# A change to a kernel

A Trainium2 kernel in raw Bass. Each change is traced through the code before it is run; then its result is given, and at the end why.

## The inputs

From the reference program:

~~~python
D_MODEL = 1024
BATCH = 1
SEQ = 512
DEPTH = 2
HEAD_DIM = 64
A_HEADS = 8
A_KV_HEADS = 2
B_GROUPS = ((128, 1), (512, 4), (2048, 16))
B_HEADS_PER_GROUP = 4
B_HEADS = len(B_GROUPS) * B_HEADS_PER_GROUP
GRID_W = 64
ROPE_THETA = 10000.0
Q_BLOCK = 128
N_EXPERTS = 16
N_GROUPS = 4
EXPERTS_PER_GROUP = N_EXPERTS // N_GROUPS
TOP_K = 2
D_EXPERT = 256
LN_EPS = 1e-5
RMS_EPS = 1e-6
DN_ALPHA = (2.0 * DEPTH) ** 0.25
DN_BETA = (8.0 * DEPTH) ** -0.25
A_Q = A_HEADS * HEAD_DIM
A_KV = A_KV_HEADS * HEAD_DIM
B_W = B_HEADS * HEAD_DIM
B_OUT = B_HEADS_PER_GROUP * HEAD_DIM
N_IN = A_Q + 2 * A_KV + 3 * B_W + 2 * D_MODEL
IN_SPLITS = (A_Q, A_Q + A_KV, A_Q + 2 * A_KV, A_Q + 2 * A_KV + B_W,
             A_Q + 2 * A_KV + 2 * B_W, A_Q + 2 * A_KV + 3 * B_W)
EPS = 1e-6
D_FF = 4 * D_MODEL
N_EVEN = (DEPTH + 1) // 2
N_ODD = DEPTH // 2
CHUNK = 128
BLOCK_Q = 128
REL_BUCKETS = 32
REL_MAX_DIST = 128
N_BIAS_HEADS = 8
SSD_D_INNER = D_MODEL
SSD_HEAD_DIM = 64
SSD_GROUPS = 4
def setup_inputs(seed=0):
    out = dict(first_inputs(seed))
    for name, value in second_inputs(seed + 1).items():
        if name != "x":
            out[name + "_2"] = value
    return out
def setup_inputs(seed=0):
    import zlib
    import numpy as np
    out = dict(_drawn_inputs(seed))
    spreads = {}
    factors = {'b_ada': 3.191,
     'q_norm_g': 8.0,
     'k_norm_g': 21.918,
     'router_bias': 2.669,
     'e_conv_b_2': 5.899,
     'e_D_2': 16.072,
     'o_sinks_2': 8.0}
    for name, (base, spread) in spreads.items():
        noise = np.random.default_rng([zlib.crc32(name.encode()), seed]).standard_normal(out[name].shape)
        drawn = base * np.exp(spread * noise) if base else spread * noise
        out[name] = jnp.asarray(drawn.astype(out[name].dtype))
    for name, factor in factors.items():
        out[name] = (out[name] * factor).astype(out[name].dtype)
    return out
~~~

## The kernel

This version passes the check below. Parts that the changes do not touch are left out, as marked.

~~~python
import itertools
import math
from contextlib import ExitStack, contextmanager
import numpy as np
import concourse.bass as bass
from concourse import mybir
F32 = mybir.dt.float32
F32R = mybir.dt.float32r
ALU = mybir.AluOpType
ACT = mybir.ActivationFunctionType
AX = mybir.AxisListType.X
P = 128
S = 512
NT = S // P
D = 1024
KD = D // P
DEPTH = 2
HD = 64
# ... lines 19 to 37 left out
class Link:
    def __init__(self, eng, sem):
        self.eng, self.sem, self.n, self.base = eng, sem, 0, 0
    def __call__(self, ins):
        self.n += 1
        ins.then_inc(self.sem, 1)
        self.eng.wait_ge(self.sem, self.base + self.n)
@contextmanager
def stage(nc, names):
    nc.reset_free_semaphores(sorted(nc.free_semaphores))
    with ExitStack() as c:
        sems = [c.enter_context(nc.semaphore(fresh(n))) for n in names.split()]
        with nc.Block() as block:
            yield (block, *sems)
        nums = sorted(s.num for s in sems)
# ... lines 53 to 68 left out
def warm_up(k, pe, bank, n=12):
    for _ in range(n):
        pe.matmul(k.ps[:, bank, 0:P], k.ident[:], k.ident[:], start=True, stop=True)
class Weights:
    NAMES = "half0_landed half1_landed high_done low_done half_read"
    def __init__(self, k, sems):
        self.k = k
        self.landed, (self.high, self.low, self.read) = sems[0:2], sems[2:5]
    def load(self, sp, u, i, pairs):
        sp.wait_ge(self.low, 2 * u + i + 1)
        for dst, src in pairs:
# ... lines 80 to 86 left out
    def split_low(self, pool, u, i, words=HALF):
        pool.wait_ge(self.high, 2 * u + i + 1)
        self.k.nc.gpsimd.tensor_tensor(self.k.parts[1][:, i, 0:words], self.k.ring[:, i, 0:words],
                                       self.k.parts[0][:, i, 0:words].bitcast(F32), ALU.subtract).then_inc(self.low, 1)
# ... lines 91 to 169 left out
        self.ps = c.enter_context(nc.psum_tensor("ps", [P, 8, 512], F32))
# ... lines 171 to 199 left out
def start_up(k, x_source, w, sums):
    nc, A = k.nc, k.A
    with ExitStack() as c:
        craw = c.enter_context(nc.sbuf_tensor(fresh("craw"), [P, 2, KD], F32))
        slots = c.enter_context(nc.sbuf_tensor(fresh("first_slots"), [P, 4, KD, 512], F32))
        acc = c.enter_context(nc.sbuf_tensor(fresh("first_acc"), [P, 4, 512], F32))
        block, in_landed, x_landed, *landed, cond_done, acc_done, stored, step = c.enter_context(
            stage(nc, "in_landed x_landed w0 w1 w2 w3 cond_done acc_done stored step"))
        @block.sync
        def _(sp):
# ... lines 210 to 215 left out
            for i in range(4):
                sp.wait_ge(acc_done, i + 1)
                sp.dma_start(sums[:, 512 * i:512 * (i + 1)], acc[:, i, :]).then_inc(stored, 16)
            sp.wait_ge(stored, 64)
# ... lines 220 to 225 left out
        def _(dve):
# ... lines 227 to 229 left out
            for i in range(4):
# ... lines 231 to 233 left out
                for q in range(1, KD):
                    ins = V.scalar_tensor_tensor(a, slots[:, i, q, :], k.cond[:, 0, q:q + 1], a, ALU.mult, ALU.add)
                    if q < KD - 1:
                        link(ins)
                ins.then_inc(acc_done, 1)
class SideModulation:
    NAMES = "side0_landed side1_landed side0_stored side1_stored side_sum side_step"
    def __init__(self, k, c, sems, which, w, dst):
        self.k, self.which, self.w, self.dst = k, which, w, dst
        self.landed, self.stored, (self.sum, self.step) = sems[0:2], sems[2:4], sems[4:6]
        self.slots = c.enter_context(k.nc.sbuf_tensor(fresh("side_slots"), [P, 2, KD, P], F32))
        self.acc = c.enter_context(k.nc.sbuf_tensor(fresh("side_acc"), [P, 2, P], F32))
    def start(self, dve):
        dve.nop().then_inc(self.sum, 2)
        for i in range(2):
            dve.nop().then_inc(self.stored[i], 16)
# ... lines 250 to 252 left out
    def work(self, dve, s, i, round_):
        V, slot = self.k.nc.vector, self.slots[:, i]
# ... lines 255 to 257 left out
        dve.wait_ge(self.stored[i], 16 * round_ + 16)
        V.tensor_reduce(self.acc[:, i, :], slot.rearrange("p k n -> p n k"), AX, ALU.add).then_inc(self.sum, 1)
    def store(self, eng, s, i):
        eng.wait_ge(self.sum, s + 3)
        eng.dma_start(self.dst(s, i), self.acc[:, i, :]).then_inc(self.stored[i], 16)
    def end(self, eng, n):
        for i in range(2):
            eng.wait_ge(self.stored[i], 16 * (n // 2) + 16)
class SideColumns:
    NAMES = "cols0_landed cols1_landed cols0_stored cols1_stored cols_sum cols_step"
    def __init__(self, k, c, sems, which, width=SIDE):
        self.k, self.which, self.width = k, which, width
        self.landed, self.stored, (self.sum, self.step) = sems[0:2], sems[2:4], sems[4:6]
        self.slots = c.enter_context(k.nc.sbuf_tensor(fresh("cols_slots"), [P, 2, KD, width], F32))
        self.acc = c.enter_context(k.nc.sbuf_tensor(fresh("cols_acc"), [P, 2, width], F32))
    def start(self, dve):
        dve.nop().then_inc(self.sum, 2)
        for i in range(2):
            dve.nop().then_inc(self.stored[i], 16)
    def load(self, sp, s, i, src):
        sp.wait_ge(self.sum, s + 1)
        sp.dma_start(self.slots[:, i], src).then_inc(self.landed[i], 16)
    def work(self, dve, s, i, round_):
        V, slot, acc, cond = self.k.nc.vector, self.slots[:, i], self.acc[:, i, :], self.k.cond[:, self.which, :]
        dve.wait_ge(self.landed[i], 16 * round_ + 16)
        dve.wait_ge(self.stored[i], 16 * round_ + 16)
        V.tensor_scalar(acc, slot[:, 0, :], cond[:, 0:1], None, ALU.mult).then_inc(self.step, 1)
        for q in range(1, KD):
            dve.wait_ge(self.step, 7 * s + q)
            ins = V.scalar_tensor_tensor(acc, slot[:, q, :], cond[:, q:q + 1], acc, ALU.mult, ALU.add)
            ins.then_inc(self.sum if q == KD - 1 else self.step, 1)
    def store(self, eng, s, i, dst):
        eng.wait_ge(self.sum, s + 3)
        eng.dma_start(dst, self.acc[:, i, :]).then_inc(self.stored[i], 16)
    def end(self, eng, n):
        for i in range(2):
            eng.wait_ge(self.stored[i], 16 * (n // 2) + 16)
class ModulationTail:
    NAMES = "b_landed sums_landed ones_done b_done sum_done mod_done"
    def __init__(self, k, c, sems, sums, b, n, out, plus_one, gains):
        sb = lambda n_, s: c.enter_context(k.nc.sbuf_tensor(fresh(n_), s, F32))
        self.k, self.sums, self.b, self.n, self.out, self.plus_one, self.gains = k, sums, b, n, out, plus_one, gains
        self.b_landed, self.landed, self.ones_done, self.b_done, self.sum_done, self.mod_done = sems
        self.acc, self.raw, self.ones, self.bcol = sb("sums", [P, n, P]), sb("braw", [n + 16, P]), sb("ones_m", [P, 1]), sb("bcol", [P, n + 16])
        self.nr = n + (16 if gains is not None else 0)
    def load(self, sp):
        n = self.n
        sp.dma_start(self.acc[:], self.sums).then_inc(self.landed, 16)
        sp.dma_start(self.raw[0:n, :], self.b.rearrange("(j p) -> j p", p=P)).then_inc(self.b_landed, 16)
        if self.gains is not None:
            sp.dma_start(self.raw[n:n + 16, :], self.gains.rearrange("g (k p) -> (g k) p", p=P)).then_inc(self.b_landed, 16)
        sp.wait_ge(self.landed, 16)
    def add_up(self, pe):
        k, nr = self.k, self.nr
        pe.wait_ge(self.b_landed, 16 if self.gains is None else 32)
        pe.transpose(k.ps[:, 7, 0:nr], self.raw[0:nr, :], k.ident[0:nr, 0:nr]).then_inc(self.b_done, 1)
        pe.wait_ge(self.landed, 16)
        pe.wait_ge(self.ones_done, 1)
        for j in range(self.n):
            mm = pe.matmul(k.ps[:, 6, j:j + 1], self.acc[:, j, :], self.ones[:], start=True, stop=True)
        mm.then_inc(self.sum_done, 1)
    def start(self, dve):
        self.k.nc.vector.memset(self.ones[:], 1.0).then_inc(self.ones_done, 1)
    def finish(self, dve, link):
        V, k, n, nr, bcol, out = self.k.nc.vector, self.k, self.n, self.nr, self.bcol, self.out
        dve.wait_ge(self.b_done, 1)
        link(V.tensor_copy(bcol[:, 0:nr], k.ps[:, 7, 0:nr]))
        for a in self.plus_one:
            link(V.tensor_scalar(bcol[:, a:a + KD], bcol[:, a:a + KD], 1.0, None, ALU.add))
        dve.wait_ge(self.sum_done, 1)
        link(V.tensor_tensor(out[:, 0:n], k.ps[:, 6, 0:n], bcol[:, 0:n], ALU.add))
        if self.gains is not None:
            link(V.tensor_tensor(out[:, 8:24], out[:, 8:24], bcol[:, n:n + 16], ALU.mult))
        dve.nop().then_inc(self.mod_done, 1)
def norm_to_hT(k, out, rms, eps, scale, shift, affine=None, store=None, src=None, mod=None):
    nc = k.nc
    src = k.x if src is None else src
    rounds = 1 if affine is None or store is not None else 2
    with ExitStack() as c:
        sb = lambda n, s: c.enter_context(nc.sbuf_tensor(fresh(n), s, F32))
        xn = k.ring[:].rearrange("p b n -> p (b n)").rearrange("p (t d) -> p t d", t=NT)
# ... lines 339 to 346 stand in the diff
        def _(sp):
            if tail is not None:
                tail.load(sp)
            if affine is not None:
                for i in range(2):
                    sp.dma_start(gb[:, i, :], bcast(affine[i], 0, P)).then_inc(gb_landed, 16)
                sp.wait_ge(gb_landed, 32)
            if store is not None:
                for t in range(NT):
                    sp.wait_ge(x_done, t + 1)
                    sp.dma_start(store[t], src[:, t, :]).then_inc(stored, 16)
                sp.wait_ge(stored, 16 * NT)
        @block.vector
        def _(dve):
            link = Link(dve, step)
            V = nc.vector
            def statistics(r, t):
                V.bn_stats(st[:, t, 0, :], src[:, t, 0:512])
                link(V.bn_stats(st[:, t, 1, :], src[:, t, 512:D]))
                link(V.bn_aggr(mv[:, t, :], st[:, t, :, :].rearrange("p a b -> p (a b)")))
                v = tmp[:, r, t:t + 1]
                var = mv[:, t, 1:2]
                if rms:
                    link(V.tensor_tensor(v, mv[:, t, 0:1], mv[:, t, 0:1], ALU.mult))
                    link(V.tensor_tensor(v, v, var, ALU.add))
                    var = v
                V.tensor_scalar(v, var, eps, None, ALU.add).then_inc(var_done, 1)
            def invert(r, t):
                dve.wait_ge(root_done, r * NT + t + 1)
                f = rstd[:, r, t:t + 1]
                if rms:
                    V.reciprocal(f, f).then_inc(factors, 1)
                else:
                    link(V.reciprocal(f, f))
                    V.scalar_tensor_tensor(nb[:, r, t:t + 1], mv[:, t, 0:1], -1.0, f, ALU.mult, ALU.mult).then_inc(factors, 1)
            def affine_rows(t):
                dve.wait_ge(normed, t + 1)
                x = src[:, t, :]
                link(V.tensor_tensor(x, x, gb[:, 0, :], ALU.mult))
                ins = V.tensor_tensor(x, x, gb[:, 1, :], ALU.add)
                if store is not None:
                    ins.then_inc(x_done, 1)
                else:
                    link(ins)
            if tail is not None:
                tail.start(dve)
            for r in range(rounds):
                for t in range(NT):
                    if r == 1:
                        affine_rows(t)
                    statistics(r, t)
                    if t >= 1:
                        invert(r, t - 1)
                invert(r, NT - 1)
                if r == 0 and affine is not None:
                    dve.wait_ge(gb_landed, 32)
            if store is not None:
                for t in range(NT):
                    affine_rows(t)
# ... lines 406 to 423 stand in the diff
                act.wait_ge(factors, r * NT + t + 1)
                dst = xn[:, t, :] if r == rounds - 1 and store is None else src[:, t, :]
                if rms:
                    ins = nc.scalar.activation(dst, src[:, t, :], ACT.Copy, scale=rstd[:, r, t:t + 1])
                else:
                    ins = nc.scalar.activation(dst, src[:, t, :], ACT.Identity, scale=rstd[:, r, t:t + 1], bias=nb[:, r, t:t + 1])
                ins.then_inc(normed, 1)
            for r in range(rounds):
                for t in range(NT):
                    act.wait_ge(var_done, r * NT + t + 1)
                    nc.scalar.activation(rstd[:, r, t:t + 1], tmp[:, r, t:t + 1], ACT.Sqrt).then_inc(root_done, 1)
                    if t >= 1:
                        normalise(r, t - 1)
                normalise(r, NT - 1)
# ... lines 438 to 456 stand in the diff
        def _(pe):
            if store is None:
                def transposes(t, qs):
                    pe.wait_ge(normed, (rounds - 1) * NT + t + 1)
                    for q in qs:
                        mm = pe.transpose(k.ps[:, q, t * P:(t + 1) * P], xn[:, t, q * P:(q + 1) * P], k.ident[:])
                        if t == NT - 1:
                            mm.then_inc(t_done, 1)
                if tail is None:
                    for t in range(NT):
                        transposes(t, range(KD))
                else:
                    for t in range(NT):
                        if t == 2:
                            tail.add_up(pe)
                        transposes(t, range(6))
                    pe.wait_ge(tail.mod_done, 1)
                    for t in range(NT):
                        transposes(t, (6, 7))
def in_projection(k, w, hT, T, w_side, side_out):
    nc = k.nc
    plan = [(0, 512, "qa"), (512, 512, "kva v0")] + [(C_QKD + 512 * i, 512, "qkd") for i in range(3)] + [(C_VD + 256, 512, "vc")]
    plan += [(C_GATE + 512 * i, 512, "gate") for i in range(4)]
    with ExitStack() as c:
        v0c = T["v0c"]
        block, *sems, free_act, free_dve, step = c.enter_context(
            stage(nc, f"{Weights.NAMES} {SideModulation.NAMES} free_act free_dve step"))
        W = Weights(k, sems[0:5])
        side = SideModulation(k, c, sems[5:], 0, lambda s, i: w_side(s), lambda s, i: side_out(s))
        ST = 6 * KD
        side_tiles = lambda u: range(ST * u // len(plan), ST * (u + 1) // len(plan))
        @block.sync
        def _(sp):
            for u, (c0, n, kind) in enumerate(plan):
                for i in range(2):
                    if kind in ("qkd", "gate"):
                        W.load(sp, u, i, [(W.raw(i, KD, 256), w[:, :, c0 + 256 * i:c0 + 256 * (i + 1)])])
                    elif kind == "kva v0":
                        v, ks = W.raw(i, KD // 2, n), slice(4 * i, 4 * i + 4)
                        W.load(sp, u, i, [(v[:, :, 0:256], w[:, ks, c0:c0 + 256]), (v[:, :, 256:512], w[:, ks, C_VD:C_VD + 256])])
                    else:
                        W.load(sp, u, i, [(W.raw(i, KD // 2, n), w[:, 4 * i:4 * i + 4, c0:c0 + n])])
                for s in side_tiles(u):
                    side.load(sp, s, s % 2)
        @block.tensor
        def _(pe):
            W.start_read(pe)
            for u, (c0, n, kind) in enumerate(plan):
                if u >= 2:
                    pe.wait_ge(free_act, u - 1)
                    pe.wait_ge(free_dve, u - 1)
                if kind in ("qkd", "gate"):
                    feature_unit(k, pe, W, hT, u, u % 2)
                else:
                    token_unit(k, pe, W, hT, u, u % 2, n)
        @block.gpsimd
        def _(pool):
            W.start_low(pool)
            for u in range(len(plan)):
                for i in range(2):
                    W.split_low(pool, u, i)
        @block.scalar
        def _(act):
            for u in range(len(plan) + 1):
                if u < len(plan):
                    for i in range(2):
                        W.split_high(act, u, i, 16 * u + (32 if u else 16))
                v, kind, b = u - 1, plan[u - 1][2], (u - 1) % 2
                if u == 0:
                    for s in side_tiles(u):
                        side.store(act, s, s % 2)
                    continue
                W.done(act, v, 0 if kind == "qkd" else 1)
                for j in range(4 if kind == "gate" else 2):
                    p = k.ps[:, 4 * b + j, :]
                    if kind == "gate":
                        last = nc.scalar.activation(T["gates"][:, 4 * (v - 6) + j, :], p, ACT.Sigmoid)
                    elif kind == "qkd":
                        dst, p, mul = qkd_dst(T, 4 * (v - 2) + j, p)
                        last = nc.scalar.activation(dst, p, ACT.Copy, scale=mul)
# ... lines 537 to 582 left out
        dst, mul = T["q0T"][:, m, :], HD ** -0.5
    elif m < 6:
        dst, mul = T["qcT"][:, m - 2, :], HD ** -0.5
    elif m < 8:
        dst, mul = T["k0T"][:, m - 6, REACH:REACH + S], 1.0
    else:
        dst, mul = T["kcT"][:, m - 8, :], 1.0
    if m % 6 < 2:
        p = p.rearrange("p (r i) -> p i r", r=CLS)
        dst = dst.rearrange("p (i r) -> p i r", r=CLS)
    return dst, p, mul
def rope_qk(k, gq, gk, T, mod):
    nc = k.nc
    NH = A_HEADS + A_KV
    with ExitStack() as c:
# ... lines 598 to 606 left out
        block, in_landed, sq_done, ms_done, root_done, ro_done, t_done, out_a, step, *sems = c.enter_context(
            stage(nc, f"in_landed sq_done ms_done root_done ro_done t_done out_a step {ModulationTail.NAMES}"))
        tail = ModulationTail(k, c, sems, *mod)
# ... lines 610 to 617 left out
        def _(act):
# ... lines 619 to 623 left out
            nc.scalar.activation(ms[:], ms[:], ACT.Sqrt).then_inc(root_done, 1)
            for q in range(3, 6):
                act.wait_ge(t_done, q + 1)
# ... lines 627 to 631 left out
        def _(dve):
# ... lines 633 to 637 left out
            dve.wait_ge(root_done, 1)
# ... lines 639 to 641 left out
            for t in range(NT):
# ... lines 643 to 653 left out
                link(nc.vector.tensor_tensor(po[:, :, :, 0], po[:, :, :, 0], t1[:], ALU.subtract))
# ... lines 655 to 661 left out
            for q in range(3):
                dve.wait_ge(t_done, q + 1)
# ... lines 664 to 666 left out
        def _(pe):
            tail.add_up(pe)
            for t in range(NT):
                pe.wait_ge(ro_done, t + 1)
                for q in range(6):
                    src = ro[:, t, 2 * q:2 * q + 2, :] if q < 4 else k2[:, t, 2 * (q - 4):2 * (q - 4) + 2, :]
                    mm = pe.transpose(k.ps[:, q, t * P:(t + 1) * P], src.rearrange("p h d -> p (h d)"), k.ident[:])
                    if t == NT - 1:
                        mm.then_inc(t_done, 1)
def attention(k, units, loads=()):
    nc = k.nc
    with ExitStack() as c:
# ... lines 679 to 681 left out
        bank = (0, 1, 6, 7)
# ... lines 683 to 686 left out
        block, s_ready, max_done, exp_done, t_ready, t_out, o_ready, o_out, step, moved = c.enter_context(
            stage(nc, "s_ready max_done exp_done t_ready t_out o_ready o_out step moved"))
# ... lines 689 to 724 left out
        def _(act):
            for i in range(N):
# ... lines 727 to 731 left out
                src = k.ps[:, bank[i % 4], 0:W(i)] if u.get("bias") is None else sc[:, i % 2, 0:W(i)]
                l = u["l"] if u.get("l") is not None else ls[:, i % 4:i % 4 + 1]
                if u.get("sink") is not None:
                    nc.scalar.activation(es[:, i % 4:i % 4 + 1], u["sink"], ACT.Exp, bias=nm[:, i % 4:i % 4 + 1])
                nc.scalar.activation(pr[:, i % 4, 0:W(i)], src, ACT.Exp, bias=nm[:, i % 4:i % 4 + 1],
                                     accum_out=l).then_inc(exp_done, 1)
        @block.vector
        def _(dve):
            link = Link(dve, step)
            for ahead in range(N + 3):
                i = ahead
                if i < N:
# ... lines 744 to 749 left out
                    if u.get("bias") is None:
                        nc.vector.tensor_reduce(n, s, AX, ALU.max, negate=True).then_inc(max_done, 1)
                    else:
# ... lines 753 to 755 left out
                        link(nc.vector.tensor_tensor_reduce(sc[:, i % 2, 0:W(i)], s, u["bias"], 1.0, 2 * NEG, ALU.add, ALU.max, m))
# ... lines 757 to 780 left out
def combine_groups(k, T, rows):
# ... lines 782 to 784 left out
    with ExitStack() as c:
        sb = lambda n, s: c.enter_context(nc.sbuf_tensor(fresh(n), s, F32))
        U0 = sb("U0c", [P, CLS, BG, HD + 2])
        M = sb("Mx", [P, 16])
# ... lines 789 to 791 left out
        block, moved, f_in, f_done, ob_done, t_done, out_act, step, row_done, row_out = c.enter_context(
            stage(nc, "moved f_in f_done ob_done t_done out_act step row_done row_out"))
        U = [U0[:].rearrange("p t h d -> p (t h) d"), T["U1"][:].rearrange("p t h d -> p (t h) d"),
# ... lines 795 to 802 left out
        def _(dve):
# ... lines 804 to 810 left out
            for g in range(3):
                ins = nc.vector.tensor_tensor(f[:, g, :], U[g][:, :, HD + 1], M[:], ALU.subtract)
            ins.then_inc(f_in, 1)
# ... lines 814 to 825 left out
            for q in range(6):
                dve.wait_ge(out_act, q + 1)
                link(nc.vector.tensor_tensor(T["oT"][1][:, q, :], k.ps[:, q, :], T["oT"][0][:, q, :].bitcast(F32), ALU.subtract))
        @block.scalar
        def _(act):
            act.wait_ge(f_in, 1)
            nc.scalar.activation(f[:], f[:], ACT.Exp).then_inc(f_done, 1)
            for q in range(6):
                act.wait_ge(t_done, q + 1)
# ... lines 835 to 837 left out
        def _(pe):
# ... lines 839 to 845 left out
            for q in range(4):
                for t in range(NT):
                    mm = pe.transpose(k.ps[:, q, t * P:(t + 1) * P], T["oa"][:, t, q * P:(q + 1) * P], k.ident[:])
                mm.then_inc(t_done, 1)
            pe.wait_ge(ob_done, 1)
            for q in range(2):
# ... lines 852 to 854 left out
                mm.then_inc(t_done, 1)
def branches(k, wa, wb, wo, T, grow, w_side, side_out):
    nc = k.nc
    with ExitStack() as c:
        tmp = c.enter_context(nc.sbuf_tensor(fresh("tmp_b"), [P, 2, 2, S], F32))
        mT = pair_of(nc, c, "merged", [P, KD, S])
        block, *sems, pair_out, merged, res_out, step = c.enter_context(
            stage(nc, f"{Weights.NAMES} {SideColumns.NAMES} pair_out merged res_out step"))
        W = Weights(k, sems[0:5])
        side = SideColumns(k, c, sems[5:], 1)
# ... lines 865 to 909 left out
        def _(dve):
# ... lines 911 to 913 left out
            for m in range(KD):
# ... lines 915 to 922 left out
                V.tensor_tensor(mT[1][:, m, :], t1, mT[0][:, m, :].bitcast(F32), ALU.subtract).then_inc(merged, 1)
# ... lines 924 to 946 left out
def moe(k, l, hT, wg, wu, wd, grow):
    nc = k.nc
    G = N_EXP // EPG
    U = BlockUnits()
    with ExitStack() as c:
# ... lines 952 to 954 left out
        rb, before = sb("rb", [P, N_EXP]), sb("before_sb", [P, 4, 4])
# ... lines 956 to 968 left out
        xb, ex = sb("x_block", [P, 2, D]), sb("x_exact", [P, KD, P])
# ... lines 970 to 983 left out
        (block, in_landed, pk_landed, w_split, ones_done, logit, score, score_t, mask_done, ranked, rows_done, of_done,
         raw0, raw1, raw2, raw3, x0_landed, x1_landed, high, low_dve, low_pool, unit_read, t_done, ex_done, xs_done,
         sg_done, act_done, at_done, ah_done, al_done, y_done, y0_stored, y1_stored, step) = c.enter_context(
            stage(nc, "in_landed pk_landed w_split ones_done logit score score_t mask_done ranked rows_done of_done "
                      "raw0 raw1 raw2 raw3 x0_landed x1_landed high low_dve low_pool unit_read t_done ex_done xs_done "
# ... lines 989 to 997 left out
        def _(sp):
# ... lines 999 to 1010 left out
            def x_rows(b):
                if b >= 2:
                    sp.wait_ge(t_done, b - 1)
# ... lines 1014 to 1034 left out
        def _(pool):
# ... lines 1036 to 1039 left out
            for b in range(NB):
# ... lines 1041 to 1044 left out
                nc.gpsimd.tensor_tensor(part(1, s), raw(s), part(0, s).bitcast(F32), ALU.subtract).then_inc(low_pool, 1)
# ... lines 1046 to 1054 left out
        def _(pe):
# ... lines 1056 to 1072 left out
            def to_features(b):
# ... lines 1074 to 1079 left out
                mm.then_inc(t_done, 1)
# ... lines 1081 to 1128 left out
        def _(act):
# ... lines 1130 to 1135 left out
            def exact(b):
                act.wait_ge(t_done, b + 1)
                if b >= 1:
                    act.wait_ge(xs_done, b)
                for q in range(KD):
                    last = nc.scalar.activation(ex[:, q, :], k.ps[:, 2 + q // 4, (q % 4) * P:(q % 4 + 1) * P], ACT.Identity,
                                                scale=pk[:, 1, q:q + 1], bias=pk[:, 0, q:q + 1])
# ... lines 1143 to 1148 left out
            exact(0)
            for b in range(NB + 1):
                v = b - 1
                if b + 1 < NB:
                    exact(b + 1)
# ... lines 1154 to 1173 left out
        def _(dve):
# ... lines 1175 to 1179 left out
            V.tensor_tensor(wp[1][:], wr[:], wp[0][:].bitcast(F32), ALU.subtract).then_inc(w_split, 1)
# ... lines 1181 to 1213 left out
            fit = ex[0:1].rearrange("p k n -> p (k n)")[:, 0:NB * N_EXP].rearrange("p (b e) -> p b e", e=N_EXP)
# ... lines 1215 to 1223 left out
            link(V.tensor_tensor(pick[:, 0, :], total[:], pick[:, 1, :], ALU.subtract))
# ... lines 1225 to 1227 left out
            link(V.tensor_tensor(mask, mask, slot[:], ALU.subtract))
# ... lines 1229 to 1232 left out
            def split_low(s):
# ... lines 1234 to 1236 left out
                V.tensor_tensor(part(1, s), raw(s), part(0, s).bitcast(F32), ALU.subtract).then_inc(low_dve, 1)
            def split_x(b):
# ... lines 1239 to 1242 left out
                link(V.tensor_copy(hi[:], ex[:]))
                V.tensor_tensor(lo[:], ex[:], hi[:].bitcast(F32), ALU.subtract).then_inc(xs_done, 1)
# ... lines 1245 to 1252 left out
            for b in range(NB + 1):
# ... lines 1254 to 1259 left out
                if v >= 0:
                    dve.wait_ge(ah_done, v + 1)
                    hi, lo = (aT[v % 2][a][:].rearrange("p f n -> p (f n)") for a in range(2))
                    V.tensor_tensor(lo, k.ps[:, 4, 256 * (v % 2):256 * (v % 2 + 1)], hi.bitcast(F32), ALU.subtract).then_inc(al_done, 1)
# ... lines 1264 to 1275 left out
def first_layer(k, l, last_store):
# ... lines 1277 to 1279 left out
    with ExitStack() as c:
        sb = lambda n, s: c.enter_context(nc.sbuf_tensor(fresh(n), s, F32))
        g1, g2 = sb("g1row", [P, D]), sb("g2row", [P, D])
        with ExitStack() as m:
            sm = lambda n, s: m.enter_context(nc.sbuf_tensor(fresh(n), s, F32))
            T = {"gates": sm("gates", [P, 16, S])}
            with ExitStack() as q:
# ... lines 1287 to 1300 left out
                with ExitStack() as b:
                    with ExitStack() as r:
# ... lines 1303 to 1306 left out
                        band, cls = (b.enter_context(nc.sbuf_tensor(fresh(n), s, F32)) for n, s in (("band", [P, 3, BG, 256]), ("cls", [P, 2, BG, P])))
# ... lines 1308 to 1315 left out
        with ExitStack() as m:
            hT = pair_of(nc, m, "hT", [P, KD, S])
            norm_to_hT(k, hT, False, LN_EPS, k.mod[:, 32:40], k.mod[:, 24:32], affine=(A["ln1_g"][l], A["ln1_b"][l]))
            ex = lambda ap, kp: ap.rearrange("l e (p k) n -> l e p k n", k=kp)[l]
            moe(k, l, hT, ex(A["w_exp_gate"], KD), ex(A["w_exp_up"], KD), ex(A["w_exp_down"], 2), g2)
# ... lines 1321 to 1330 left out
def dilated_units(T, band, cls):
    units = []
    for t in range(NT):
        for h in range(BG):
            p0, u = 64 * (h % 2), T["U0"][:, t, h, :]
            units.append(dict(q=T["q0T"][p0:p0 + 64, h // 2, t * P:(t + 1) * P],
                              k=T["k0T"][p0:p0 + 64, h // 2, t * P:t * P + 256],
                              bias=band[:, 0 if t == 0 else 2 if t == NT - 1 else 1, h, :],
                              v=[T["v0"][:, t + j, h * HD:(h + 1) * HD] for j in range(2)],
                              out=u[:, 0:HD], l=u[:, HD:HD + 1], m=u[:, HD + 1:HD + 2]))
            for g in range(2):
                u = T[f"U{g + 1}"][:, t, h, :]
                i = 2 * g + h // 2
                units.append(dict(q=T["qcT"][p0:p0 + 64, i, t * P:(t + 1) * P], k=T["kcT"][p0:p0 + 64, i, t * P:(t + 1) * P],
                                  bias=cls[:, g, h, :], v=[T["vc"][:, t, (4 * g + h) * HD:(4 * g + h + 1) * HD]],
# ... lines 1346 to 1352 left out
def project(k, w, hT, plan, loads=(), side_of=None):
    nc = k.nc
    N = len(plan)
    with ExitStack() as c:
        block, *sems, free_act, free_dve, moved = c.enter_context(
            stage(nc, Weights.NAMES + (f" {SideColumns.NAMES}" if side_of is not None else "") + " free_act free_dve moved"))
        W = Weights(k, sems[0:5])
        side = SideColumns(k, c, sems[5:], 1) if side_of is not None else None
# ... lines 1361 to 1400 left out
        def _(act):
            for u in range(N + 1):
# ... lines 1403 to 1405 left out
                if u >= 1:
                    _c, n, major, f, dst = plan[u - 1]
                    W.done(act, u - 1, 1)
                    for j in range(4 if f == "silu" else 1 if major == "few" else 2):
# ... lines 1410 to 1412 left out
                        else:
                            last = nc.scalar.activation(dst[j], src, ACT.Copy, scale=f)
# ... lines 1415 to 1438 left out
def out_projection(k, w, src, kt, y, first):
    nc = k.nc
    with stage(nc, Weights.NAMES + " y_done spare") as (block, *sems, y_done, _s):
        W = Weights(k, sems)
# ... lines 1443 to 1477 left out
def mlp(k, w1, w2, hT, y, side_of=None):
    nc = k.nc
    with ExitStack() as c:
        hid = pair_of(nc, c, "hid", [P, KD, S])
        ex = c.enter_context(nc.sbuf_tensor(fresh("hid_exact"), [P, 4, S], F32))
        block, *sems, free_dve, hid_done, step = c.enter_context(
            stage(nc, Weights.NAMES + (f" {SideColumns.NAMES}" if side_of is not None else "") + " free_dve hid_done step"))
        W = Weights(k, sems[0:5])
        C = 4
        side = SideColumns(k, c, sems[5:], 1, 192) if side_of is not None else None
# ... lines 1488 to 1527 left out
        def _(dve):
# ... lines 1529 to 1534 left out
            with dve.Fori(0, C) as ch:
                link.n, link.base = 1, 32 * ch
                for j in range(2):
                    if side is not None:
                        side.work(dve, 4 * ch + j, j, 2 * ch)
                    for m in range(4):
                        W.done(dve, 4 * ch + j, m // 2)
                        q, e = 4 * j + m, ex[:, m, :]
# ... lines 1543 to 1547 left out
                        V.tensor_tensor(hid[1][:, q, :], e, hid[0][:, q, :].bitcast(F32), ALU.subtract).then_inc(hid_done, 1)
# ... lines 1549 to 1557 left out
def add_normed(k, y, gate, mod, store=None):
    nc = k.nc
    with ExitStack() as c:
        sb = lambda n, s: c.enter_context(nc.sbuf_tensor(fresh(n), s, F32))
        st, mv, ms = sb("stats_y", [P, NT, 2, 6]), sb("mv_y", [P, NT, 2]), sb("ms_y", [P, NT])
        block, row_done, var_done, root_done, x_done, stored, step, *sems = c.enter_context(
            stage(nc, "row_done var_done root_done x_done stored step" + (f" {ModulationTail.NAMES}" if mod is not None else "")))
        tail = ModulationTail(k, c, sems, *mod) if mod is not None else None
# ... lines 1566 to 1575 left out
        def _(sp):
            if tail is not None:
                tail.load(sp)
            if store is not None:
                for t in range(NT):
                    sp.wait_ge(x_done, t + 1)
                    sp.dma_start(store[:, t, :], k.x[:, t, :]).then_inc(stored, 16)
                sp.wait_ge(stored, 16 * NT)
        @block.scalar
        def _(act):
            act.wait_ge(var_done, 1)
            nc.scalar.activation(ms[:], ms[:], ACT.Sqrt).then_inc(root_done, 1)
        @block.vector
        def _(dve):
# ... lines 1590 to 1599 left out
            nc.vector.tensor_scalar(ms[:], ms[:], RMS_EPS, None, ALU.add).then_inc(var_done, 1)
            dve.wait_ge(root_done, 1)
            link(nc.vector.reciprocal(ms[:], ms[:]))
            for t in range(NT):
# ... lines 1604 to 1606 left out
                nc.vector.tensor_tensor(k.x[:, t, :], k.x[:, t, :], y[:, t, :], ALU.add).then_inc(x_done, 1)
            if tail is not None:
                tail.finish(dve, link)
            dve.wait_ge(x_done, NT)
def relative_bias(k, mod, x_source):
# ... lines 1612 to 1615 left out
    with ExitStack() as c:
# ... lines 1617 to 1619 left out
        block, in_landed, neg_done, row_done, row_out, moved, x_landed, step, *sems = c.enter_context(
            stage(nc, f"in_landed neg_done row_done row_out moved x_landed step {ModulationTail.NAMES}"))
        tail = ModulationTail(k, c, sems, *mod)
# ... lines 1623 to 1654 left out
def bias_loads(k, bias, a):
    out = []
    for h in range(8):
        at = h * P * BIAS_W + P - 1
        out.append((bias[:, h, :], k.scratch[at:at + P * (BIAS_W - 1)].rearrange("(p n) -> p n", n=BIAS_W - 1)[:, a:512]))
    return out
def convolution(k, xbc, T):
    nc = k.nc
    A = k.A
    with ExitStack() as c:
# ... lines 1665 to 1667 left out
        block, in_landed, wt_done, w_out, dt_t, dt_out, first_tap, conv_done, silu_done, t_done, t_out, step = c.enter_context(
            stage(nc, "in_landed wt_done w_out dt_t dt_out first_tap conv_done silu_done t_done t_out step"))
# ... lines 1670 to 1689 left out
        def _(act):
            def token_major(q):
                act.wait_ge(t_done, q + 1)
                dst = T["xh"][:, :, q * P:(q + 1) * P] if q < 8 else T["Bt"][:, :, q - 8, :]
                nc.scalar.copy(dst, k.ps[:, 1 + q % 2, :].rearrange("p (t n) -> p t n", t=NT)).then_inc(t_out, 1)
            def tap(q):
                if q >= 3:
                    act.wait_ge(silu_done, q - 2)
                nc.scalar.activation(cv[:, q % 3, :], xbc[:, q, 0:S], ACT.Identity, scale=w[:, q:q + 1], bias=w[:, 64 + q:65 + q]).then_inc(first_tap, 1)
# ... lines 1699 to 1714 left out
        def _(pe):
# ... lines 1716 to 1720 left out
            for q in range(12):
# ... lines 1722 to 1726 left out
                mm.then_inc(t_done, 1)
def ssd(k, xbc, T):
# ... lines 1729 to 1731 left out
    with ExitStack() as c:
# ... lines 1733 to 1767 left out
        def _(act):
# ... lines 1769 to 1771 left out
            nc.scalar.activation(e[:], e[:], ACT.Exp, scale=-1.0).then_inc(exp1, 1)
# ... lines 1773 to 1776 left out
            for i, (ch, g) in enumerate(units):
                act.wait_ge(seg_done, i + 1)
                for r in range(R):
                    h = g * R + r
                    last = nc.scalar.activation(seg[:, i % 2, r, :], seg[:, i % 2, r, :], ACT.Exp, bias=nacs[:, ch, h:h + 1])
# ... lines 1782 to 1818 left out
        def _(dve):
# ... lines 1820 to 1848 left out
            link(V.tensor_tensor(dte[:], etot[:], cs[:], ALU.subtract))
# ... lines 1850 to 1903 left out
def column_of(k, row, n, out, factor=1.0):
    nc = k.nc
    with ExitStack() as c:
        raw = c.enter_context(nc.sbuf_tensor(fresh("rraw"), [max(n, 2), P], F32))
        block, landed, t_done, col_out = c.enter_context(stage(nc, "landed t_done col_out"))
# ... lines 1909 to 1913 left out
        def _(pe):
            pe.wait_ge(landed, 16)
            pe.transpose(k.ps[:, 0, 0:n], raw[0:n, :], k.ident[0:n, 0:n]).then_inc(t_done, 1)
        @block.vector
        def _(dve):
            dve.wait_ge(t_done, 1)
            nc.vector.tensor_scalar(out[:, 0:n], k.ps[:, 0, 0:n], factor, None, ALU.mult).then_inc(col_out, 1)
            dve.wait_ge(col_out, 1)
def diff_attention(k, qT, kT, v, bias, lam, lam_init, y):
    nc = k.nc
    with ExitStack() as c:
# ... lines 1925 to 1933 left out
        block, in_landed, ld_done, ld_exp, s_ready, max_done, exp_done, p_ready, t_ready, t_out, o_ready, o_out, step = c.enter_context(
            stage(nc, "in_landed ld_done ld_exp s_ready max_done exp_done p_ready t_ready t_out o_ready o_out step"))
# ... lines 1936 to 1972 left out
        def _(act):
            act.wait_ge(ld_done, 1)
            nc.scalar.activation(ld[:], ld[:], ACT.Exp).then_inc(ld_exp, 1)
            for i in range(N + 2):
                if i < N:
# ... lines 1978 to 1980 left out
                    for m in range(2):
                        last = nc.scalar.activation(pr[:, i % 2, m, 0:W(i)], sc[:, i % 2, m, 0:W(i)], ACT.Exp,
                                                    bias=nm[:, i % 2, m:m + 1], accum_out=ls[:, i % 2, m:m + 1])
# ... lines 1984 to 1997 left out
        def _(dve):
# ... lines 1999 to 2005 left out
            link(V.tensor_tensor(nlam[:], ld[:, 1:2], ld[:, 0:1], ALU.subtract))
            link(V.tensor_scalar(nlam[:], nlam[:], -lam_init, None, ALU.add))
            for i in range(N + 1):
                if i < N:
                    h, t = units[i]
                    b = bias[:, h, 512 - W(i):512]
# ... lines 2012 to 2028 left out
def head_norm_T(k, y, nh, width, mult, scale, out):
    nc = k.nc
    idle = k.ring[:].rearrange("p b n -> p (b n)")[:, 0:NT * D].rearrange("p (t n) -> p t n", t=NT)
    with ExitStack() as c:
        ms = c.enter_context(nc.sbuf_tensor(fresh("ms_h"), [P, NT, nh], F32))
        block, sq_done, ms_done, root_done, y_done, t_done, out_act, step = c.enter_context(
            stage(nc, "sq_done ms_done root_done y_done t_done out_act step"))
        nt = nh * width // P
        @block.scalar
        def _(act):
# ... lines 2039 to 2041 left out
            nc.scalar.activation(ms[:], ms[:], ACT.Sqrt).then_inc(root_done, 1)
            for q in range(nt):
                act.wait_ge(t_done, q + 1)
                if scale is None:
                    nc.scalar.copy(out[0][:, q, :], k.ps[:, q, :]).then_inc(out_act, 1)
                else:
                    nc.scalar.activation(out[0][:, q, :], k.ps[:, q, :], ACT.Copy, scale=scale).then_inc(out_act, 1)
            act.wait_ge(out_act, nt)
        @block.vector
        def _(dve):
# ... lines 2052 to 2057 left out
            dve.wait_ge(root_done, 1)
# ... lines 2059 to 2065 left out
            for q in range(nt):
                dve.wait_ge(out_act, q + 1)
                low, high = out[1][:, q, :], out[0][:, q, :].bitcast(F32)
                if scale is None:
                    link(V.tensor_tensor(low, k.ps[:, q, :], high, ALU.subtract))
                else:
                    link(V.scalar_tensor_tensor(low, k.ps[:, q, :], scale, high, ALU.mult, ALU.subtract))
        @block.tensor
        def _(pe):
            for t in range(NT):
                pe.wait_ge(y_done, t + 1)
                for q in range(nt):
                    mm = pe.transpose(k.ps[:, q, t * P:(t + 1) * P], y[:, t, q * P:(q + 1) * P], k.ident[:])
                    if t == NT - 1:
                        mm.then_inc(t_done, 1)
def transposed(k, src, nt, out, low=None):
    nc = k.nc
    with stage(nc, "t_done out_act out_dve") as (block, t_done, out_act, out_dve):
        @block.tensor
        def _(pe):
            for q in range(nt):
                for t in range(NT):
                    mm = pe.transpose(k.ps[:, q, t * P:(t + 1) * P], src(t, q), k.ident[:])
                mm.then_inc(t_done, 1)
        @block.scalar
        def _(act):
            for q in range(nt):
                act.wait_ge(t_done, q + 1)
# ... lines 2094 to 2096 left out
        def _(dve):
            if low is not None:
                for q in range(nt):
                    dve.wait_ge(out_act, q + 1)
                    nc.vector.tensor_tensor(low[:, q, :], k.ps[:, q, :], out[:, q, :].bitcast(F32), ALU.subtract).then_inc(out_dve, 1)
                dve.wait_ge(out_dve, nt)
def even_mixer(k, h, hT, y, side_of):
# ... lines 2104 to 2106 left out
    with ExitStack() as m:
# ... lines 2108 to 2110 left out
        with ExitStack() as c:
# ... lines 2112 to 2116 left out
            bias = sb("bias", [P, 8, 512])
            project(k, w, hT, plan, loads=bias_loads(k, bias, 0), side_of=[side_of[0][:, :, 0:12 * SIDE], side_of[1][:, 0:12 * SIDE]])
            diff_attention(k, qT, kT, v, bias, A["e_lambda_2"][0], lam_init, yd)
# ... lines 2120 to 2144 left out
def retention_inputs(k, T):
# ... lines 2146 to 2149 left out
    with ExitStack() as c:
# ... lines 2151 to 2155 left out
        block, in_landed, ro_done, t_done, out_act, x_done, step = c.enter_context(
            stage(nc, "in_landed ro_done t_done out_act x_done step"))
# ... lines 2158 to 2163 left out
        def _(dve):
# ... lines 2165 to 2167 left out
            for i, n in enumerate(("rq", "rk")):
                for t in range(NT):
# ... lines 2170 to 2173 left out
                    link(V.tensor_tensor(o[:, :, 0, :], o[:, :, 0, :], tt, ALU.subtract))
# ... lines 2175 to 2178 left out
            for h in range(H):
                dve.wait_ge(out_act, h + 1)
                nc.vector.tensor_tensor(T["QxT"][:, h, :].rearrange("p (t l) -> p t l", t=NT), k.ps[:, h, :].rearrange("p (t l) -> p t l", t=NT),
                                        bcast(xi[:, h, :], 1, NT), ALU.mult).then_inc(x_done, 1)
                kz = T["rk"][:].rearrange("p t (h d) -> p t h d", h=H)[:, :, h, :]
                link(V.tensor_scalar(kz, ro[1][:, :, h].rearrange("p t e j -> p t (e j)"), zeta[:, h:h + 1], None, ALU.mult))
            dve.wait_ge(x_done, H)
        @block.scalar
        def _(act):
            for q in range(2 * H):
                act.wait_ge(t_done, q + 1)
# ... lines 2190 to 2192 left out
        def _(pe):
            for i in range(2):
                for t in range(NT):
                    pe.wait_ge(ro_done, NT * i + t + 1)
                    for h in range(H):
                        mm = pe.transpose(k.ps[:, 4 * i + h, t * P:(t + 1) * P], ro[i][:, t, h].rearrange("p e j -> p (e j)"), k.ident[:])
                        if t == NT - 1:
                            mm.then_inc(t_done, 1)
# ... lines 2201 to 2208 left out
        block, in_landed, front, s_done, back, y_out, st_done, step = c.enter_context(
            stage(nc, "in_landed front s_done back y_out st_done step"))
# ... lines 2211 to 2267 left out
        block, in_landed, done = c.enter_context(stage(nc, "in_landed done"))
# ... lines 2269 to 2278 left out
def odd_mixer(k, h, hT, y, side_of):
# ... lines 2280 to 2282 left out
    with ExitStack() as m:
# ... lines 2284 to 2305 left out
        with ExitStack() as c:
# ... lines 2307 to 2313 left out
            for h in range(8):
                p0, g = 64 * (h % 2), h // 4
                for t in range(NT):
                    a = max(0, t - 1)
                    units.append(dict(q=sqT[p0:p0 + 64, h // 2, t * P:(t + 1) * P], k=kT[p0:p0 + 64, g, a * P:(t + 1) * P],
                                      bias=sw[:, h, 0 if t else P:256], sink=sink[:, h:h + 1],
# ... lines 2320 to 2389 left out
~~~

## The check

Each version is built for the chip and then run in the instruction-level simulator with its race detector on. The run must end, and the outputs must be finite and agree with the reference within bounds. A version can fail by a data race, a semaphore race, a deadlock, NaN or inf, wrong values, a read of memory that it has not written, or a refusal by the build. The simulator fills memory that was never written with NaN and refuses most reads of bytes that still belong to an earlier tile. The race detector takes semaphore waits and drains, with what follows from them, as order. Queue order serves between TensorE's matmuls and transposes, except in the row-tile case below; on another engine it does not order a compute instruction's write after an earlier compute instruction's read, whatever the distance. It also counts as data races, when nothing orders them, two engines on one PSUM bank and 32-partition quadrant, reads included; two matmuls from different row tiles of one tiling mode into one bank and quadrant; and two Pool instructions in which different Q7 cores both read or both write the same 16 partitions, the cores being counted from each operand's start partition. A wait on an engine's compute instruction covers its earlier compute instructions. Most reads of SBUF or PSUM bytes last written under another tensor's name are refused, padding included.

## Change 1, to the kernel above

~~~diff
--- before.py
+++ after.py
@@ -339,8 +339,8 @@
         ex, st, mv = sb("exact", [P, 4, S]), sb("stats", [P, NT, 2, 6]), sb("mv", [P, NT, 2])
         tmp, rstd, nb = (sb(n, [P, rounds, NT]) for n in ("var", "rstd", "neg_mean"))
         gb = sb("gb", [P, 2, D]) if affine is not None else None
-        names = "gb_landed var_done root_done factors normed t_done high_out exact out_pool stored x_done step"
-        block, gb_landed, var_done, root_done, factors, normed, t_done, high_out, exact, out_pool, stored, x_done, step, *sems = c.enter_context(
+        names = "gb_landed var_done root_done factors normed t_done high_out exact exact_act low_odd out_pool stored x_done step"
+        block, gb_landed, var_done, root_done, factors, normed, t_done, high_out, exact, exact_act, low_odd, out_pool, stored, x_done, step, *sems = c.enter_context(
             stage(nc, names if mod is None else f"{names} {ModulationTail.NAMES}"))
         tail = ModulationTail(k, c, sems, *mod) if mod is not None else None
         @block.sync
@@ -406,18 +406,16 @@
                 return
             if tail is not None:
                 tail.finish(dve, link)
-            for q in range(KD):
+            for q in range(0, KD, 2):
                 dve.wait_ge(high_out, q + 1)
-                if q >= 4 and q % 2 == 0:
+                if q >= 4:
                     dve.wait_ge(out_pool, q // 2 - 1)
-                ins = V.tensor_scalar(ex[:, q % 4, :], k.ps[:, q, :], scale[:, q:q + 1],
-                                      shift[:, q:q + 1] if shift is not None else None,
-                                      ALU.mult, ALU.add if shift is not None else ALU.bypass)
-                if q % 2 == 0:
-                    ins.then_inc(exact, 1)
-                else:
-                    link(ins)
-                    link(V.tensor_tensor(out[1][:, q, :], ex[:, q % 4, :], out[0][:, q, :].bitcast(F32), ALU.subtract))
+                V.tensor_scalar(ex[:, q % 4, :], k.ps[:, q, :], scale[:, q:q + 1],
+                                shift[:, q:q + 1] if shift is not None else None,
+                                ALU.mult, ALU.add if shift is not None else ALU.bypass).then_inc(exact, 1)
+                dve.wait_ge(exact_act, q // 2 + 1)
+                V.tensor_tensor(out[1][:, q + 1, :], ex[:, (q + 1) % 4, :], out[0][:, q + 1, :].bitcast(F32), ALU.subtract).then_inc(low_odd, 1)
+            dve.wait_ge(low_odd, KD // 2)
         @block.scalar
         def _(act):
             def normalise(r, t):
@@ -438,19 +436,24 @@
             if tail is not None:
                 act.wait_ge(tail.mod_done, 1)
             if store is None:
+                def scaled(dst, q):
+                    if shift is not None:
+                        return nc.scalar.activation(dst, k.ps[:, q, :], ACT.Identity, scale=scale[:, q:q + 1], bias=shift[:, q:q + 1])
+                    return nc.scalar.activation(dst, k.ps[:, q, :], ACT.Copy, scale=scale[:, q:q + 1])
                 for q in range(KD):
                     act.wait_ge(t_done, q + 1)
-                    if shift is not None:
-                        ins = nc.scalar.activation(out[0][:, q, :], k.ps[:, q, :], ACT.Identity, scale=scale[:, q:q + 1], bias=shift[:, q:q + 1])
-                    else:
-                        ins = nc.scalar.activation(out[0][:, q, :], k.ps[:, q, :], ACT.Copy, scale=scale[:, q:q + 1])
-                    ins.then_inc(high_out, 1)
+                    scaled(out[0][:, q, :], q).then_inc(high_out, 1)
+                    if q % 2:
+                        if q >= 4:
+                            act.wait_ge(low_odd, q // 2 - 1)
+                        scaled(ex[:, q % 4, :], q).then_inc(exact_act, 1)
                 act.wait_ge(high_out, KD)
         @block.gpsimd
         def _(pool):
             if store is None:
                 for q in range(0, KD, 2):
                     pool.wait_ge(exact, q // 2 + 1)
+                    pool.wait_ge(high_out, q + 1)
                     nc.gpsimd.tensor_tensor(out[1][:, q, :], ex[:, q % 4, :], out[0][:, q, :].bitcast(F32), ALU.subtract).then_inc(out_pool, 1)
                 pool.wait_ge(out_pool, KD // 2)
         @block.tensor
~~~

### Trace

1. The diff in order.
   - Hunk 1: adds semaphores `exact_act` and `low_odd` to `names` and to the unpacking.
   - Hunk 2 (Vector): the loop runs over even q only. It writes `ex` slots 0 and 2 from bank q, and subtracts row q + 1 from slots 1 and 3. It waits on `high_out`, `out_pool`, `exact_act`, and increments `exact`, `low_odd`. The `link` calls go.
   - Hunk 3 (Scalar): a helper `scaled`. For odd q a second activation goes from bank q into `ex[:, q % 4, :]`, after a `low_odd` wait for q >= 4, and increments `exact_act`.
   - Hunk 3 (Pool): one more wait, `high_out >= q + 1`.

2. Names. The string reads gb_landed, var_done, root_done, factors, normed, t_done, high_out, exact, exact_act, low_odd, out_pool, stored, x_done, step: 14. The targets come in the same order, also 14, then `*sems`. With a tail the six names of `ModulationTail.NAMES` fall into `sems`, as its constructor unpacks. The total of 20 is below the 34 that `moe` opens. No buffer grows: `ex` stays `[P, 4, S]`.

3. Does the Vector engine read bank q while Scalar reads it? The Trainium skill's PSUM page says that two engines on one bank and quadrant collide, reads included. Vector reads banks 0, 2, 4, 6 only. For bank 0 it waits `high_out >= 1`, which is Scalar's only read of bank 0, already complete. For bank 4 it waits 5, for bank 6 it waits 7. Scalar's second reads are of banks 1, 3, 5, 7, which Vector no longer touches here. The even banks have one Scalar read and then one Vector read, ordered; the odd banks have Scalar alone.

4. Can PE still be writing a bank that Scalar or Vector reads? `t_done` is incremented by the t = 3 transpose of each q, and the skill's tensor page has matmuls finishing in program order. Without a tail the t = 3 row gives counts 1 to 8 for q 0 to 7. With a tail, q 0 to 5 come first and then 6 and 7 after `mod_done`, again counts 1 to 8. Both new Scalar reads follow `act.wait_ge(t_done, q + 1)`; Vector follows through `high_out`. Tail results in banks 6 and 7 are read by Vector in `finish` before `mod_done`, and PE waits for that before it overwrites them.

5. Odd rows, by hand.
   - q = 1: Scalar writes `out[0]` row 1 (high_out 2), then slot 1 (exact_act 1), with no reuse wait. Vector in its trip q = 0 waits `exact_act >= 1`, reads slot 1 and `out[0]` row 1, and increments low_odd to 1. Does that wait cover the high row as well? The high activation stands earlier on Scalar, and the check says that a wait on an engine's compute instruction covers its earlier compute instructions.
   - q = 3: slot 3, exact_act 2; Vector's trip q = 2 waits 2, low_odd 2.
   - q = 5: slot 1 again; Scalar waits `5 // 2 - 1` = 1, so the trip that read slot 1 for row 1 is complete.
   - q = 7: slot 3, Scalar waits 2, the read for row 3. Vector's trip q = 6 waits exact_act 4.
   
   The reuse waits name the right readers, and the write after write on each slot is ordered through the same chain.

6. Even rows. Trip q = 0 writes slot 0, exact 1; q = 2 writes slot 2, exact 2; q = 4 waits out_pool 1, Pool's read of slot 0; q = 6 waits out_pool 2, Pool's read of slot 2. Pool at q = 0, 2, 4, 6 waits exact 1, 2, 3, 4 and high_out 1, 3, 5, 7. Does it read `out[0]` row q after its write? high_out q + 1 is that row's increment, since Scalar issues rows in order and is the only incrementer.

7. Removed links. Before, the link after the odd `tensor_scalar` ordered its write against the subtraction on the same engine. That write is now Scalar's, and `exact_act` stands in its place. The two Vector instructions left in a trip are independent: one writes slot q % 4, the other reads slot (q + 1) % 4. The last link also held Vector until `out[1]` was written; `dve.wait_ge(low_odd, KD // 2)` waits for 4, the number of trips. `tail.finish` keeps its own links, so `scale` and `shift` are finished before Vector uses them, and Scalar keeps `mod_done`.

8. Can these waits form a cycle? Scalar at q = 5 needs Vector's trip 0, which needs high_out 1, exact_act 1 and no Pool count. Vector's trip 4 needs high_out 5, which Scalar issues before q = 5, and out_pool 1, which needs exact 1 and high_out 1. Scalar at q = 7 needs trip 2, which needs high_out 3 and exact_act 2. Vector's trip 6 needs out_pool 2, which needs exact 2. Scalar's waits for Vector and Vector's waits for Pool all point to earlier trips, so none closes on itself.

9. Is each semaphore fed by one engine and finished by the end? high_out 8, Scalar, awaited by Scalar itself; exact_act 4, awaited by Vector; exact 4, awaited by Pool; low_odd 4, awaited by Vector; out_pool 4, awaited by Pool. The last reads of banks 6 and 7 are thus both waited for inside the stage. With `store` given, Vector returns early and Scalar and Pool skip their parts, leaving the new semaphores unused.

10. Legality and values. `scaled(ex...)` is an activation from PSUM into an SBUF float32 tile with the pointer operands the high activation already takes; Scalar may read PSUM. The formula is scale * x + shift, or scale * x where `shift` is None, as the removed Vector form gave. Low is then exact minus high, as before. Pool's operands are all SBUF. Slots 1 and 3 are written by Scalar under `ex` before Vector's first read.

11. Weighing: the riskiest new access is Scalar's rewrite of slot 1 at q = 5 against Vector's read for row 1, and `act.wait_ge(low_odd, q // 2 - 1)` closes it with value 1. The bank split by parity keeps Vector off the odd banks, and `high_out` orders Scalar and Vector on the even ones. No fault was met in the printed lines, so the forecast is that the version passes.

Verdict before the run: it passes the check (chance of passing: 95 in 100).

### Result

The version passed the check. It also gave the right result on a Trainium2 chip.

## Why change 1 passed

A near version failed with a data race:

~~~text
PsumBankConflict: PSUM bank conflict (core 0): Activation READ(ps) and the earlier DVE READ(ps) both use PSUM bank 0, partitions 0-31, and nothing orders them: the earlier instruction is DVE instruction #61 and engine Activation is only synchronized with DVE instructions through #60.
[cut]
~~~

From that version to this one:

~~~diff
--- before.py
+++ after.py
@@ -408,5 +408,5 @@
                 tail.finish(dve, link)
             for q in range(0, KD, 2):
-                dve.wait_ge(t_done, q + 1)
+                dve.wait_ge(high_out, q + 1)
                 if q >= 4:
                     dve.wait_ge(out_pool, q // 2 - 1)
~~~

The easiest place to break is PSUM bank q for even q, which two engines read: Scalar in `scaled(out[0][:, q, :], q)` and Vector in `V.tensor_scalar(ex[:, q % 4, :], k.ps[:, q, :], ...`. The rule comes from the skill's PSUM page, the check and the message alike: two engines on one bank and 32-partition quadrant must be ordered, even when both only read.

`dve.wait_ge(high_out, q + 1)` orders them. `high_out` is incremented by Scalar's read of bank q itself, so Vector starts on banks 0, 2, 4 and 6 after Scalar has finished there. The odd banks need no such wait, because the rewritten code gives both of their reads to Scalar.

The near version had `dve.wait_ge(t_done, q + 1)` there. `t_done` comes from PE's transposes, and Scalar waits for the same count, so both engines were released onto bank 0 with nothing between them. The message names that pair: an Activation read and the earlier DVE read #61, both of `ps` in bank 0, partitions 0-31, with Activation synchronized only through #60.

The reuse of `ex` slots 1 and 3 is held separately by `act.wait_ge(low_odd, q // 2 - 1)`, with values 1 and 2.

The trace in hindsight. The forecast was right. Step 3 decided it: it tied `high_out` to Scalar's only read of each even bank and left the odd banks to Scalar alone. That is the order whose loss the near version's message reports.

Step 2 has a false count: "below the 34 that `moe` opens". The `moe` tuple holds 33 semaphores besides `block`; the 20 counted for this stage is right, so the comparison stands.

The recounted slot waits in steps 5 and 6 agree with the code. The pass, in the simulator and on the chip, settles the doubts about deadlock, slot reuse and the dropped links for this version. No deciding step rested on left-out lines.

To carry over. When reads of PSUM banks are redistributed between Scalar and Vector, check for each bank that two engines still share that the later reader is ordered after the other engine's read, by a wait on a semaphore that this read increments or by another wait or drain from which its completion follows; that TensorE has filled the bank is not enough.
